# Hyena long-convolution mixer and gated feed-forward block with RMS normalisation

A Trainium2 kernel in Tile, and a series of changes to it. Each change is traced through the code, then its result is given.

The kernel normalises 1024 rows, runs eight channel blocks through projections, short and long convolutions and a gate, and projects the result back with a residual. It then applies a SiLU-gated feed-forward layer and a final norm. TensorE multiplies float32r high and low halves in three terms, and the gate and up products are formed from seven block products on quarter blocks and their sums (`T1` to `T4`, `B11`, `B21`, `B22`). Large SBUF tiles share one-slot tags, and PSUM has two tags, `mm` and `cv`, of two slots each. Around the hand-over to the feed-forward layer the PE, DVE and Activation queues keep the order of the code, and semaphores for each tile's dependences order engines, DMAs and slot reuse.

## The inputs

The reference program's inputs, by name, type and shape:

~~~text
x: float32 [1, 1024, 1024]
norm_mix: float32 [1, 1024]
norm_ffn: float32 [1, 1024]
norm_final: float32 [1024]
hy_w_in: float32 [1, 1024, 3072]
hy_b_in: float32 [1, 3072]
hy_conv_w: float32 [1, 3, 3072]
hy_conv_b: float32 [1, 3072]
hy_f_w1: float32 [1, 33, 64]
hy_f_b1: float32 [1, 64]
hy_f_w2: float32 [1, 64, 64]
hy_f_b2: float32 [1, 64]
hy_f_w3: float32 [1, 64, 64]
hy_f_b3: float32 [1, 64]
hy_f_freq: float32 [1, 64]
hy_f_wout: float32 [1, 64, 2048]
hy_decay: float32 [1, 2, 1024]
hy_skip: float32 [1, 1024]
hy_w_out: float32 [1, 1024, 1024]
hy_b_out: float32 [1, 1024]
na_w_qkv: float32 [0, 1024, 3072]
na_b_qkv: float32 [0, 3072]
na_rpb: float32 [0, 16, 15, 31]
na_w_o: float32 [0, 1024, 1024]
na_b_o: float32 [0, 1024]
ffn_w_gate: float32 [1, 1024, 2816]
ffn_w_up: float32 [1, 1024, 2816]
ffn_w_down: float32 [1, 2816, 1024]
~~~

## The kernel

This version passes the check below. Parts that the changes do not touch are left out, as marked.

~~~python
from contextlib import ExitStack
import numpy as np
import concourse.bass as bass
import concourse.tile as tile
from concourse import mybir
from concourse.masks import make_identity
from concourse._compat import with_exitstack
F32 = mybir.dt.float32
F32R = mybir.dt.float32r
AF = mybir.ActivationFunctionType
ALU = mybir.AluOpType
AX = mybir.AxisListType
D = 1024
L = 1024
F = 2816
P = 128
NB = 8
TCKW = dict(schedule_with_timeline_sim=True)
POS = (0, 1, 3, 6, 4, 5, 7, 2)
KAPPA = float(np.sqrt(0.5))
EPS = 1e-6
MAGIC = 12582912.0
INV2PI = float(np.float32(1.0 / (2.0 * np.pi)))
PI_IN = float(np.nextafter(np.float32(np.pi), np.float32(0)))
# ... lines 25 to 55 left out
def packed(inputs, const):
    def diag2(w):
        n, c = w.shape
        o = np.zeros((2 * n, 2 * c), np.float32)
        o[:n, :c] = w
        o[n:, c:] = w
        return o
    def columns(v, n):
        return np.asarray(v).reshape(n, P).T
# ... lines 65 to 70 left out
    vec = [np.tile(np.asarray(inputs[k]).reshape(64), 2)[:, None] for k in
# ... lines 72 to 89 left out
def hyena_ffn_kernel(ctx: ExitStack, tc: tile.TileContext, a: dict, out: bass.AP):
    nc = tc.nc
    V, S, G, T = nc.vector, nc.scalar, nc.gpsimd, nc.tensor
    xv = a["x"][0].rearrange("(m j) d -> m j d", j=NB)
    ov = out[0].rearrange("(m j) d -> m j d", j=NB)
    TERMS = ((0, 0), (0, 1), (1, 0))
    sb = ctx.enter_context(tc.tile_pool(name="sb", bufs=1))
    ps = ctx.enter_context(tc.tile_pool(name="ps", bufs=2, space=bass.MemoryType.PSUM))
    def mm_psum(name):
        return ps.tile([P, 1024], F32, tag="mm", name=name)
    def cv_psum(name):
        return ps.tile([P, 1024], F32, tag="cv", name=name)
    def slot(tag, name, shape=(1024,), dt=F32):
        return sb.tile([P, *shape], dt, tag=tag, name=name)
    def small(name, *shape, tag=None, bufs=1, dt=F32):
        return sb.tile([P, *shape], dt, tag=tag or name, name=name, bufs=bufs)
    def load(dst, src):
        return nc.sync.dma_start(dst, src).ins
    def split(hi, lo, src, eng=None):
        S.copy(hi, src)
        (eng or V).tensor_tensor(lo, src, hi.bitcast(F32), ALU.subtract)
    u2 = [
        [slot(f"u{part}{th}", f"u{part}{th}", (NB, 512), F32R) for th in range(2)]
        for part in "hl"
    ]
    def gemm(pt, w, k, first, last, halves=(0, 1)):
# ... lines 116 to 124 left out
    def low_dma(hi, lo, src):
        S.activation(lo, hi.bitcast(F32), AF.Copy, scale=-1.0)
        G.dma_start(lo.bitcast(F32), src, accum_op=ALU.add)
    def split_dma(hi, lo, src):
        S.copy(hi, src)
        low_dma(hi, lo, src)
    def split_y(i, src, eng=None):
        for th in range(2):
            split(u2[0][th][:, i, :], u2[1][th][:, i, :], src[:, th * 512 : (th + 1) * 512], eng)
# ... lines 134 to 142 left out
    def rstd_of(ss, n, nm):
        w = small(nm, 32, tag=f"rs{n}", bufs=2)
        rt, r0, q = (w[:, i * n : (i + 1) * n] for i in range(3))
        S.activation(rt, ss, AF.Sqrt, bias=epst)
        return ss, rt, r0, q
    def rstd_rest(ss, rt, r0, q):
        V.reciprocal(r0, rt)
        V.scalar_tensor_tensor(q, ss, EPS, r0, ALU.add, ALU.mult)
        V.scalar_tensor_tensor(q, q, -0.5, r0, ALU.mult, ALU.mult)
        V.scalar_tensor_tensor(r0, q, 1.5, r0, ALU.add, ALU.mult)
        return r0
    w_raw, w_hl = {}, {}
    w_count = [0]
    def w_load(n, tag="wt"):
        wt = slot(tag, f"wt{n}", (NB, P))
        load(wt, a["hy_w_in"][0][:, n * P : (n + 1) * P].rearrange("(k p) c -> p k c", p=P))
        w_raw[n] = wt
    def w_high(n, tag=None):
        whl = slot(tag or f"whl{w_count[0] % 2}", f"whl{n}", (2, NB, P), F32R)
        w_count[0] += 1
        S.copy(whl[:, 0], w_raw[n])
        w_hl[n] = whl[:, 0], whl[:, 1]
    def w_low(n):
        low_dma(*w_hl[n], w_raw.pop(n))
    def w_split(n):
        w_high(n)
        w_low(n)
    z_psum = {}
    def project(n, ks, halves=(0, 1)):
        if n not in z_psum:
            z_psum[n] = mm_psum(f"z{n}")
        for k in ks:
            gemm(z_psum[n], [x[:, k, :] for x in w_hl[n]], k, k == 0, k == NB - 1, halves)
# ... lines 176 to 220 left out
    def idle_products(n):
        for _ in range(n):
            T.transpose(idle[:, 0:P], ident, ident)
    def spread_weight():
        for h in range(2):
            c = slice(h * 512, (h + 1) * 512)
            pt = cv_psum(f"gain{h}")
            T.matmul(pt[:, 0:512], rows[0:1, 1, 0:P], rows[0:1, 0, c], start=True, stop=True)
            V.tensor_scalar(gmix[:, c], pt[:, 0:512], 1.0, None, ALU.mult)
    xns, tps = {}, {}
    def square(j):
        S.activation(
            slot("sT", f"jk{j}"), xs[j], AF.Square, scale=1.0 / 32.0, accum_out=sums[:, j : j + 1]
        )
    rs = {}
    roots = {}
    def root(j, n=1):
        roots[j] = rstd_of(sums[:, j : j + n], n, f"ra{j}")
    def rstd(j, n=1):
        r = rstd_rest(*roots.pop(j))
        for q in range(n):
            rs[j + q] = r[:, q : q + 1]
    def scaled(j):
        xn = xns[j] = slot(("s0", "s1", "xz", "vz")[j % 4], f"xn{j}")
        V.scalar_tensor_tensor(xn, xs[j], rs[j], gmix, ALU.mult, ALU.mult)
    def turn_in(j):
        pt = (mm_psum if j in (0, 2) else cv_psum)(f"tp{j}")
        for k in range(NB):
            T.transpose(pt[:, k * P : (k + 1) * P], xns[j][:, k * P : (k + 1) * P], ident)
        tps[j] = pt.rearrange("p (k m) -> p k m", k=NB)
    def u_of(part, j):
        return u2[part][j // 4][:, :, j % 4 * P : (j % 4 + 1) * P]
    def u_high(j):
        S.copy(u_of(0, j), tps[j])
    def u_low(j):
        V.tensor_tensor(u_of(1, j), tps[j], u_of(0, j).bitcast(F32), ALU.subtract)
# ... lines 257 to 265 left out
    def half(t, li):
        return t[:, li // 2, li % 2 * 512 : (li % 2 + 1) * 512]
# ... lines 268 to 276 left out
    def mlp_turns(li):
        ar = half(ark, li)
        V.tensor_scalar(ar, mlp_psum[li][:, 0:512], cols2[:, li + 1 : li + 2], turn, ALU.add, ALU.mult)
    def mlp_wrap(li):
        ar, kq = half(ark, li), half(ark, 3)
        V.tensor_scalar(kq, ar, MAGIC, None, ALU.add)
        V.scalar_tensor_tensor(ar, kq, MAGIC, ar, ALU.subtract, ALU.subtract)
    def mlp_sin(li):
        S.activation(half(hnn, li), half(ark, li), AF.Sin, scale=-2.0 * PI_IN)
    def both_mm():
        pm = mlp_psum[3] = cv_psum("pboth")
        for h in range(2):
            T.matmul(pm[:, h * 512 : (h + 1) * 512], both[:, h], half(hnn, 2), start=True, stop=True)
    def hs_parts():
        for h in range(2):
            c = slice(h * 512, (h + 1) * 512)
            pm = mlp_psum[3][:, c]
            S.copy(hs[:, c], pm)
            V.tensor_tensor(hs[64:128, c], pm[64:128], hs[64:128, c].bitcast(F32), ALU.subtract)
# ... lines 296 to 308 left out
    yd = ctx.enter_context(tc.tile_pool(name="yd", bufs=1, space=bass.MemoryType.DRAM))
    xb = yd.tile([P, NB, 1024], F32, tag="xb", name="xb")
    ydram = [yd.tile([P, 1024], F32, tag=f"yd{i}", name=f"yd{i}") for i in range(NB - 2)]
    def weights_of(n):
        return (cols[:, 24 + 24 * i + n : 25 + 24 * i + n] for i in range(3))
    def conv_base(z, n):
        _, w1_, _ = weights_of(n)
        S.activation(z, z_psum[n], AF.Identity, bias=beta[:, n : n + 1], scale=w1_)
    def conv_rest(z, n):
        w0, _, w2_ = weights_of(n)
# ... lines 319 to 329 left out
    def tap_buf():
        if not tap_bufs:
            two = slot("gg0", "taps", (2, 1024))
            tap_bufs.extend([two[:, 0], two[:, 1], slot("ct_g", "tap2")])
        n_tap[0] += 1
        return tap_bufs[(n_tap[0] - 1) % 3]
    second = {}
    def conv_dma(z, n, between=None):
        w0, _, w2_ = weights_of(n)
        pt = z_psum.pop(n)
        ta, tb = tap_buf(), tap_buf()
        S.activation(ta[:, 128:1024], pt[:, 0:896], AF.Copy, scale=w0)
        S.activation(ta[:, 1:128], pt[:, 896:1023], AF.Copy, scale=w0)
        S.copy(ta[:, 0:1], edge[:, n, 0:1])
        G.dma_start(z, ta, accum_op=ALU.add)
        if between:
            between()
        S.activation(tb[:, 0:896], pt[:, 128:1024], AF.Copy, scale=w2_)
        S.activation(tb[:, 896:1023], pt[:, 1:128], AF.Copy, scale=w2_)
        S.copy(tb[:, 1023:1024], edge[:, n, 1:2])
        second[n] = z, tb
    def second_tap(n):
        z, tb = second.pop(n)
        G.dma_start(z, tb, accum_op=ALU.add)
    def ab_tiles(tag, nm):
        ab = slot(tag, nm + "ab", (2, 2, 4, P))
        return ab[:, 0], ab[:, 1]
    def butterfly(av, bv, o, nm, packed=False):
# ... lines 358 to 365 left out
        cc = ct[:, 0:4].rearrange("p (r q) c -> p r q c", r=2)
        uu, vv = ct[:, 4:6], ct[:, 6:8]
        d0, d1 = (3, 2) if packed else (2, 3)
        d1s = av[:, ::-1, d1]
        b2s = bv[:, ::-1, b2]
        steps = [
            (cc, av[:, :, 0:2], a23, ALU.add),
            (a23, av[:, :, 0:2], a23, ALU.subtract),
            (uu, bv[:, :, 1], bv[:, :, b3], om),
            (vv, bv[:, :, 1], bv[:, :, b3], op_),
            (o[:, :, 0], cc[:, :, 0], cc[:, :, 1], ALU.add),
# ... lines 377 to 380 left out
            (af[:, 1:5:3], bv[:, :, 0], b2s, ALU.subtract),
            (bf[:, 0:6:5], uu, vv[:, ::-1], ALU.add),
            (bf[:, 1:5:3], uu, vv[:, ::-1], ALU.subtract),
        ]
        for n, (dst, x, y, op) in enumerate(steps):
# ... lines 386 to 391 left out
    def run(steps, n=None):
        for x in steps:
            if x == n:
                return
    def first_level(pt, av, bv, r):
        ar, br = (t[:, r].rearrange("p j c -> p (j c)") for t in (av, bv))
        S.copy(br, pt[:, 512:1024])
        V.tensor_tensor(ar, pt[:, 0:512], br, ALU.add)
        V.tensor_tensor(br, pt[:, 0:512], br, ALU.subtract)
    F_ = {}
    fwq = slot("fwq", "fwq", (2, 2, 2, P), F32R)
    class Filter:
# ... lines 404 to 413 left out
        def ready(f):
            i = f.i
            f.fwh, f.fwl = fwq[:, i % 2, 0], fwq[:, i % 2, 1]
            S.copy(f.fwh, f.fw)
            S.activation(f.dc, f.dc, AF.Abs)
            f.hw = slot("hw", f"hw{i}", (NB, 2, P))
        def window(f, j):
            S.activation(f.hw[:, j], f.dc, AF.Exp, scale=negt[:, j : j + 1])
        def low(f):
            V.tensor_tensor(f.fwl, f.fw, f.fwh.bitcast(F32), ALU.subtract)
        def windows(f):
            f.ready()
            f.low()
            for j in range(NB):
                f.window(j)
# ... lines 429 to 439 left out
        def taps(f):
            for hf in range(2):
                hv = f.hw[:, 4 * hf : 4 * hf + 4].rearrange("p j h c -> p (j h c)")
                V.tensor_tensor(hv, f.ph[hf], hv, ALU.mult)
            V.memset(f.hw[0:1, 0, 1, :], 0.0)
# ... lines 445 to 454 left out
        def first(f, r):
            if r == 0:
                f.av, f.bv = ab_tiles("ab_g", f"g{f.i}")
            first_level(f.pg[r], f.av, f.bv, r)
        def butterfly(f):
            f.gg = slot("gg1", f"gg{f.i}", (2, NB, P))
            return butterfly(f.av, f.bv, f.gg, f"g{f.i}")
        def absolute(f):
            f.hv = f.hw.rearrange("p j h c -> p (j h c)")
            S.activation(f.hv, f.hv, AF.Abs)
        def norm(f):
            f.l1 = l1s[:, f.i % 2]
            for n in (1024, 512, 256):
                V.tensor_tensor(f.hv[:, 0:n], f.hv[:, 0:n], f.hv[:, n : 2 * n], ALU.add)
            V.tensor_tensor(f.l1, f.hv[:, 0:128], f.hv[:, 128:256], ALU.add)
# ... lines 470 to 473 left out
    def x1_base(b):
        z = blocks[b]
        z.xz = slot("xz", f"xz{b}")
        conv_base(z.xz, 8 + b)
    def x1_rest(b):
        conv_rest(blocks[b].xz, 8 + b)
    def v_conv(b, between=None):
        z = blocks[b]
        z.vz = slot("vz", f"vz{b}")
        conv_base(z.vz, 16 + b)
        conv_dma(z.vz, 16 + b, between)
# ... lines 485 to 492 left out
    def signal(b):
        z = blocks[b]
        z.s = slot(f"s{b % 2}", f"sig{b}")
        V.tensor_tensor(z.s, z.vz, z.xz, ALU.mult)
    def turn_signal(b):
        z = blocks[b]
        z.pst = cv_psum(f"pst{b}")
        for j in range(NB):
            T.transpose(z.pst[:, j * P : (j + 1) * P], z.s[:, j * P : (j + 1) * P], ident)
    def turned_signal(b):
        z = blocks[b]
        z.sT = slot("sT", f"sT{b}", (NB, P))
        S.copy(z.sT.rearrange("p j c -> p (j c)"), z.pst)
# ... lines 506 to 515 left out
    def forward_first(b, r):
        z = blocks[b]
        if r == 0:
            z.av, z.bv = ab_tiles("ab_d", f"s{b}")
        first_level(z.pp[r], z.av, z.bv, r)
    def forward_rest(b):
        z = blocks[b]
        z.ss = slot("ss", f"ss{b}", (2, NB, P))
        return butterfly(z.av, z.bv, z.ss, f"s{b}")
    def pointwise(b):
        z, gg = blocks[b], F_[b].gg
        z.cr = slot("cr", f"cr{b}", (2, NB, P))
        V.tensor_tensor(z.cr, z.ss[:, 0:1].broadcast_to([P, 2, NB, P]), gg[:, ::-1], ALU.mult)
        V.tensor_tensor(z.ss[:, 0], z.ss[:, 1], gg[:, 0], ALU.mult)
        V.scalar_tensor_tensor(z.ss[:, 1], z.ss[:, 1], -1.0, gg[:, 1], ALU.mult, ALU.mult)
        V.tensor_tensor(z.cr, z.cr, z.ss, ALU.add)
# ... lines 532 to 547 left out
    def skip_scale(b):
        s = blocks[b].s
        S.activation(s, s, AF.Copy, scale=cols2[:, 4 + b : 5 + b])
    def scale_of(b):
        z = blocks[b]
        z.rn = small(f"rn{b}", 1, tag="rn", bufs=2)
        V.reciprocal(z.rn, z.pn[:, 0:1])
    def finish(b):
        z = blocks[b]
        if not hasattr(z, "rn"):
            scale_of(b)
        V.scalar_tensor_tensor(z.s, z.py, z.rn, z.s, ALU.mult, ALU.add)
# ... lines 560 to 566 left out
    def x_plus_bias(j):
        load(xb[:, j], xv[:, j, :])
    def add_bias(j):
        G.dma_start(xb[:, j], a["hy_b_out"].partition_broadcast(P)[:, 0, :], accum_op=ALU.add)
    def first_half(n, ti):
        piece(n, 0, 512, ti)
# ... lines 573 to 681 left out
    conv_params()
    F_[0].low()
    hs_parts()
    z0 = blocks[0]
# ... lines 686 to 767 left out
    def wo_load(h, q, tag):
        raw = wo_raw[h, q] = slot(tag, f"wo{h}{q}", (2, 512))
        load(raw, wo[:, 2 * q : 2 * q + 2, h * 512 : (h + 1) * 512])
    def wo_split(h, q):
        hl = slot(wo_slots[h][q], f"wohl{h}{q}", (2, 2, 512), F32R)
        split_dma(hl[:, 0], hl[:, 1], wo_raw.pop((h, q)))
        wos[h][q] = hl[:, 0], hl[:, 1]
    yrs = {}
    def y_load(k, t):
        yrs[k] = t
        load(t, ydram[k])
    def y_high(k):
        for th in range(2):
            S.copy(u2[0][th][:, k, :], yrs[k][:, th * 512 : (th + 1) * 512])
    def y_low(k):
        for th in range(2):
            low_dma(u2[0][th][:, k, :], u2[1][th][:, k, :], yrs[k][:, th * 512 : (th + 1) * 512])
    def out_mm(o, h, j, k, terms=range(len(TERMS))):
        th, m = divmod(j, 4)
        for ti in terms:
            yi, wi = TERMS[ti]
            T.matmul(
                o,
                u2[yi][th][:, k, m * P : (m + 1) * P],
                wos[h][k // 2][wi][:, k % 2, :],
                start=(k == 0 and ti == 0),
                stop=(k == NB - 1 and ti == len(TERMS) - 1),
            )
    PAIRS = [(j, j + 4) for j in range(4)]
    po = []
    def out_part(m, ks, terms=range(len(TERMS))):
        for k in ks:
            for q, j in enumerate(PAIRS[m]):
                out_mm(po[m][:, q * 512 : (q + 1) * 512], 0, j, k, terms)
    x1_tags = ("x0", "s0", "xz", "sT", "ct_g", "ct_d", "s1", "vz")
    x1 = {}
    def x1_load(j):
        x1[j] = slot(x1_tags[j], f"x1{j}")
        load(x1[j], xb[:, j])
    b, f = NB - 1, F_[NB - 1]
    f.taps_mm()
    x1_base(b)
    f.taps()
    project(b, (0, 1))
    second_tap(b - 1)
    wo_load(0, 0, "wt")
    wo_split(0, 0)
    y_load(0, slot("hs", "yr0"))
    x1_rest(b)
    signal(b)
    wo_load(0, 1, "xz")
    wo_load(0, 2, "wt")
    y_load(1, slot("ct_g", "yr1"))
    f.spectrum_mm()
    f.first(0)
    turn_signal(b)
    f.first(1)
    turned_signal(b)
    project(b, (2,))
    steps = f.butterfly()
    run(steps, 4)
    wo_split(0, 1)
    forward_mm(b)
    forward_first(b, 0)
    forward_first(b, 1)
    project(b, range(3, NB))
    run(steps)
    y_load(2, slot("fwd2", "yr2"))
    y_load(3, slot("sT", "yr3"))
    wo_split(0, 2)
    f.absolute()
    skip_scale(b - 1)
    f.norm()
    inverse_mm(b - 1)
    scale_of(b - 1)
    x0_conv(b, True)
    wo_load(0, 3, "xz")
    yr45 = slot("whl1", "yr45", (2, 1024))
    y_load(4, yr45[:, 0])
    y_load(5, yr45[:, 1])
    wo_load(1, 0, "wt")
    po += [mm_psum("po00"), mm_psum("po01"), cv_psum("po02")]
    for k in range(6):
        y_high(k)
        y_low(k)
        for m in range(3):
            out_part(m, (k,), (0, 1))
    wo_split(0, 3)
    run(forward_rest(b))
    pointwise(b)
    for k in range(6):
        for m in range(3):
            out_part(m, (k,), (2,))
    finish(b - 1)
    gate(b - 1)
    wo_split(1, 0)
    x1_load(4)
    gffn = slot("fwd2", "gffn")
    load(gffn, a["norm_ffn"].partition_broadcast(P)[:, 0, :])
    x1_load(2)
    x1_load(3)
    wo_load(1, 1, "whl1")
    x1_load(0)
    x1_load(1)
    inverse(b)
    skip_scale(b)
    wo_load(1, 2, "wt")
    wo_load(1, 3, "hs")
    wo_split(1, 1)
    x1_load(5)
    out_part(0, (6,), (0, 2))
    out_part(1, (6,), (0, 2))
    out_part(0, (6,), (1,))
    inverse_mm(b)
    out_part(1, (6,), (1,))
    out_part(2, (6,))
    finish(b)
    gate(b)
    wo_split(1, 2)
    x1_load(7)
    x1_load(6)
    po.append(cv_psum("po03"))
    out_part(3, range(7))
    wo_split(1, 3)
    S.sqrt(warm, ones)
    NF = F // P
    NP = NF // 2
    HD = [yd.tile([P, NP, 512], F32, tag=f"hd{i}", name=f"hd{i}") for i in range(7)]
    X1D = [yd.tile([P, 1024], F32, tag=f"xd{j}", name=f"xd{j}") for j in range(NB)]
    wg, wu, wd = a["ffn_w_gate"][0], a["ffn_w_up"][0], a["ffn_w_down"][0]
    def store(dst, src):
        G.dma_start(dst, src)
    sq2a = small("sq2", NB, 2)
    sq2 = [sq2a[:, j] for j in range(NB)]
    def x1_half(j, h, o):
        c = slice(h * 512, (h + 1) * 512)
        V.tensor_tensor(x1[j][:, c], x1[j][:, c], o, ALU.add)
        S.activation(
            slot("junk", f"jq{j}{h}", (512,)),
            x1[j][:, c],
            AF.Square,
            scale=1.0 / 32.0,
            accum_out=sq2[j][:, h : h + 1],
        )
        load(X1D[j][:, c], x1[j][:, c])
    for m in range(4):
        out_part(m, (NB - 1,))
        for q, j in enumerate(PAIRS[m]):
            x1_half(j, 0, po[m][:, q * 512 : (q + 1) * 512])
    hyena.close()
    tops, rqs = {}, {}
    def t_op(nm, hi_tag, lo_tags):
        hi = slot(hi_tag, f"{nm}h", (4, 512), F32R)
        if len(lo_tags) == 1:
            lo = [slot(lo_tags[0], f"{nm}l", (4, 512), F32R)]
        else:
            lo = [slot(t, f"{nm}l{i}", (2, 512), F32R) for i, t in enumerate(lo_tags)]
        tops[nm] = (hi, lo)
    def norm_begin(j):
        w = rqs[j] = small(f"rq{j}", 32, tag="rs1", bufs=2)
        V.scalar_tensor_tensor(w[:, 0:1], sq2[j][:, 1:2], EPS, sq2[j][:, 0:1], ALU.add, ALU.add)
        S.sqrt(w[:, 1:2], w[:, 0:1])
    def norm_end(j):
        sc, rt, r0, q = (rqs[j][:, i : i + 1] for i in range(4))
        V.reciprocal(r0, rt)
        V.scalar_tensor_tensor(q, sc, -0.5, r0, ALU.mult, ALU.mult)
        V.tensor_tensor(q, q, r0, ALU.mult)
        V.scalar_tensor_tensor(r0, q, 1.5, r0, ALU.add, ALU.mult)
        for h in range(2):
            d = x1[j][:, h * 512 : (h + 1) * 512]
            V.scalar_tensor_tensor(d, d, r0, gffn[:, h * 512 : (h + 1) * 512], ALU.mult, ALU.mult)
    def normed(j):
        norm_begin(j)
        norm_end(j)
    def turned(j):
        pt = cv_psum(f"tp{j}")
        for k in range(NB):
            T.transpose(pt[:, k * P : (k + 1) * P], x1[j][:, k * P : (k + 1) * P], ident)
        return pt.rearrange("p (k m) -> p k m", k=NB)
    def cols_of(m):
        return slice(m * P, (m + 1) * P)
    def top_left(m, pt):
        ms = cols_of(m)
        S.copy(u2[0][0][:, :, ms], pt)
        S.copy(x1[m].rearrange("p (k m) -> p k m", k=NB), pt)
        return lambda: V.tensor_tensor(
            u2[1][0][:, :, ms], pt, u2[0][0][:, :, ms].bitcast(F32), ALU.subtract
        )
    class Right:
        def __init__(t, m, pt):
            t.m, t.ms, t.pt = m, cols_of(m), pt
            if m < 3:
                tt = slot("inv", f"tt{m}", (4, 4, P))
                t.t3, t.t2, t.t1, t.t4 = (tt[:, i] for i in range(4))
            else:
                ta, tb = slot("s1", "tta", (2, 4, P)), slot("xz", "ttb", (2, 4, P))
                t.t3, t.t2, t.t1, t.t4 = ta[:, 0], ta[:, 1], tb[:, 0], tb[:, 1]
            t.left = x1[m].rearrange("p (i k m) -> p i k m", i=2, k=4)
            t.b12, t.b22 = pt[:, 0:4], pt[:, 4:8]
        def sums12(t):
            S.copy(t.t3, t.b12)
            V.tensor_tensor(t.t1, t.b12, t.left[:, 0], ALU.subtract)
            V.tensor_tensor(t.t2, t.b22, t.t1, ALU.subtract)
        def sum3(t):
            V.tensor_tensor(t.t3, t.b22, t.t3, ALU.subtract)
        def sum4(t):
            V.tensor_tensor(t.t4, t.left[:, 1], t.t2, ALU.subtract)
        def high(t, nm):
            S.copy(tops[nm][0][:, :, t.ms], t.src(nm))
        def src(t, nm):
            return {"T1": t.t1, "T2": t.t2, "T3": t.t3}[nm]
        def low(t, nm, eng):
            hi, lo = tops[nm]
            n = 4 // len(lo)
            for x, l in enumerate(lo):
                ks = slice(x * n, (x + 1) * n)
                if eng is None:
                    low_dma(hi[:, ks, t.ms], l[:, :, t.ms], t.src(nm)[:, ks])
                else:
                    eng.tensor_tensor(
                        l[:, :, t.ms], t.src(nm)[:, ks], hi[:, ks, t.ms].bitcast(F32), ALU.subtract
                    )
        def part(t, nm, eng):
            t.high(nm)
            t.low(nm, eng)
        def t4_high(t):
            S.copy(u2[0][1][:, 0:4, t.ms], t.t4)
        def t4_low(t, eng):
            hi, lo = (u2[x][1][:, 0:4, t.ms] for x in range(2))
            if eng is None:
                low_dma(hi, lo, t.t4)
            else:
                eng.tensor_tensor(lo, t.t4, hi.bitcast(F32), ALU.subtract)
        def b22_high(t):
            S.copy(u2[0][1][:, 4:8, t.ms], t.b22)
        def b22_low(t):
            V.tensor_tensor(
                u2[1][1][:, 4:8, t.ms], t.b22, u2[0][1][:, 4:8, t.ms].bitcast(F32), ALU.subtract
            )
    def top_sums(m, pt):
        t = Right(m, pt)
        t.sums12()
        t.sum3()
        t.part("T2", V)
        t.sum4()
        t.part("T3", G)
        t.part("T1", G)
        t.t4_high()
        t.t4_low(G)
        t.b22_high()
        return t.b22_low
    def b_op(nm):
        if nm in tops:
            hi, lo = tops[nm]
            n = 4 // len(lo)
            return lambda k: (hi[:, k, :], lo[k // n][:, k % n, :])
        th, k0 = {"B11": (0, 0), "B21": (0, 4), "B22": (1, 4), "T4": (1, 0)}[nm]
        return lambda k: (u2[0][th][:, k0 + k, :], u2[1][th][:, k0 + k, :])
    OPS = ("fwd2", "vz", "s1", "sT", "xz")
    RAW = ("x0", "ct_g", "s0", "ct_d")
    n_op, n_raw, n_unit = [0], [0], [0]
    def w_op(nm, src):
        t = slot(OPS[n_op[0] % len(OPS)], nm, (2, 4, P), F32R)
        n_op[0] += 1
        split(t[:, 0], t[:, 1], src)
        return t
    class Unit:
        def __init__(u, i, w, nm):
            u.nm, u.early = f"{nm}{i}", {}
            raw = []
            for kh in range(2):
                r = slot(RAW[n_raw[0] % 4], f"{nm}r{i}{kh}", (4, 256))
                n_raw[0] += 1
                load(
                    r,
                    w[kh * 512 : (kh + 1) * 512, i * 256 : (i + 1) * 256].rearrange(
                        "(k p) f -> p k f", p=P
                    ),
                )
                raw.append(r)
            u.a11, u.a21 = raw[0][:, :, 0:P], raw[0][:, :, P : 2 * P]
            u.a12, u.a22 = raw[1][:, :, 0:P], raw[1][:, :, P : 2 * P]
        def begin(u, early=False):
            n = n_unit[0] % 2
            n_unit[0] += 1
            u.s_tag = ("ab_d", "ss")[n]
            if not early:
                u.sum_tiles()
            u.uu = slot(("gg1", "hw")[n], f"{u.nm}u", (3, 512))
            ab, u.dc = mm_psum(f"{u.nm}ab"), cv_psum(f"{u.nm}dc")
            u.pa, u.pb, u.pd, u.pc = ab[:, 0:512], ab[:, 512:1024], u.dc[:, 0:512], u.dc[:, 512:1024]
        def sum_tiles(u):
            t = slot(u.s_tag, f"{u.nm}s", (4, 4, P))
            u.s = [t[:, q] for q in range(4)]
        def split_sum_tiles(u):
            ta, tb = slot("fwq", f"{u.nm}sa", (2, 4, P)), slot(u.s_tag, f"{u.nm}sb", (2, 4, P))
            u.s = [ta[:, 0], ta[:, 1], tb[:, 0], tb[:, 1]]
        def product(u, pt, x, src, bn, first, t=None, ks=range(4)):
            t = w_op(f"{u.nm}{x}", src) if t is None else t
            b = b_op(bn)
            for k in ks:
                for ti, (wi, ui) in enumerate(TERMS):
                    T.matmul(
                        pt,
                        t[:, wi, k, :],
                        b(k)[ui],
                        start=first and k == 0 and ti == 0,
                        stop=k == 3 and ti == len(TERMS) - 1,
                        skip_group_check=not first,
                    )
        def p1(u, t=None):
            u.product(u.pa, "a", u.a11, "B11", True, t)
        def p1_out(u):
            S.copy(u.uu[:, 0], u.pa)
        def p2(u, t=None, ks=range(4)):
            u.product(u.pa, "b", u.a12, "B21", False, t, ks)
        def sum1(u):
            V.tensor_tensor(u.s[0], u.a21, u.a22, ALU.add)
        def sum2(u):
            V.tensor_tensor(u.s[1], u.s[0], u.a11, ALU.subtract)
        def sums(u):
            u.sum1()
            u.sum2()
        def sum3(u):
            V.tensor_tensor(u.s[2], u.a11, u.a21, ALU.subtract)
        def sum4(u):
            V.tensor_tensor(u.s[3], u.a12, u.s[1], ALU.subtract)
        def middle(u, early=False):
            if not early:
                u.product(u.pb, "f", u.s[1], "T2", True)
                V.tensor_tensor(u.uu[:, 1], u.uu[:, 0], u.pb, ALU.add)
                u.sum3()
                u.product(u.pc, "g", u.s[2], "T3", True)
            V.tensor_tensor(u.uu[:, 2], u.uu[:, 1], u.pc, ALU.add)
            u.product(u.pd, "e", u.s[0], "T1", True)
        def end_products(u, out):
            V.tensor_tensor(out[:, 2], u.uu[:, 2], u.pd, ALU.add)
            u.product(u.pc, "d", u.a22, "T4", False, u.early.get("d"))
            u.product(u.pd, "c", u.s[3], "B22", False)
        def end_sums(u, out):
            u2b = u.uu[:, 1:2].broadcast_to([P, 2, 512])
            V.tensor_tensor(out[:, 0:2], u2b, u.dc.rearrange("p (q c) -> p q c", q=2), ALU.add)
        def end(u, out, early=False):
            if not early:
                u.sum4()
            u.end_products(out)
            u.end_sums(out)
    seq = (0, 4, 1, 5, 2, 3, 6, 7)
    turns, late = {}, []
    def turn(j):
        turns[j] = turned(j)
    def post(j):
        late.append(top_left(j, turns[j]) if j < 4 else top_sums(j % 4, turns[j]))
    def post_late():
        while late:
            late.pop(0)()
    def early_op(t, src):
        split_dma(t[:, 0], t[:, 1], src)
        return t
    with tc.manual_schedule(
        engines={mybir.EngineType.PE, mybir.EngineType.DVE, mybir.EngineType.Activation}
    ):
        pts = {}
        for n, j in enumerate(seq):
            if n % 4 < 2:
                pts[n % 2] = mm_psum(f"po1{n}")
            hf = n // 2 % 2
            o = pts[n % 2][:, hf * 512 : (hf + 1) * 512]
            for k in range(NB):
                out_mm(o, 1, j, k)
            if n == 1:
                t_op("T1", "ab_g", ("gg0",))
                t_op("T2", "cr", ("fwd01",))
                t_op("T3", "whl1", ("hs", "wt"))
            if 1 <= n <= 6:
                turn(seq[n - 1])
            if n == 7:
                turn(6)
                pq = slot("ss", "pq", (2, 2, 4, P), F32R)
                early_op(pq[:, 0], ug.a12)
                S.copy(pq[:, 1, 0], uu_.a12)
            x1_half(j, 1, o)
            if n < 7:
                post_late()
                if n == 6:
                    ug.sum2()
                normed(j)
            if 1 <= n <= 6:
                post(seq[n - 1])
            if n == 3:
                ug = Unit(0, wg, "wg")
            if n == 4:
                uu_ = Unit(0, wu, "wu")
                pre = slot("whl0", "pre", (2, 2, 4, P), F32R)
                early_op(pre[:, 0], ug.a11)
            if n == 5:
                early_op(pre[:, 1], uu_.a11)
                ug.s_tag = "ab_d"
                ug.split_sum_tiles()
                ug.sum1()
            if n == 6:
                post_late()
        ug.begin(True)
        uu_.begin(True)
        ug.sum3()
        norm_begin(7)
        low_dma(pq[:, 1, 0], pq[:, 1, 1], uu_.a12)
        r6 = Right(2, turns[6])
        r6.sums12()
        norm_end(7)
        r6.high("T2")
        r6.b22_high()
        r6.high("T1")
        r6.low("T1", None)
        ug.p1(pre[:, 0])
        uu_.p1(pre[:, 1])
        r6.sum3()
        r6.low("T2", V)
        ug.p1_out()
        ug.early = {"f": w_op("wg0f", ug.s[1])}
        turn(7)
        r6.sum4()
        r6.high("T3")
        r6.low("T3", None)
        r6.b22_low()
        r7 = Right(3, turns[7])
        r7.sums12()
        r6.t4_high()
        r6.t4_low(None)
        uu_.p1_out()
        r7.sum3()
        ug.p2(pq[:, 0])
        uu_.p2(pq[:, 1], (0, 1))
        r7.part("T2", V)
        ug.early["g"] = w_op("wg0g", ug.s[2])
        r7.part("T3", V)
        r7.part("T1", V)
        r7.sum4()
        ug.early["e"] = w_op("wg0e", ug.s[0])
        ug.product(ug.pb, "f", None, "T2", True, ug.early["f"])
        r7.t4_high()
        r7.b22_high()
        r7.t4_low(V)
        V.tensor_tensor(ug.uu[:, 1], ug.uu[:, 0], ug.pb, ALU.add)
        r7.b22_low()
        ug.product(ug.pc, "g", None, "T3", True, ug.early["g"])
        uu_.p2(pq[:, 1], (2, 3))
        V.tensor_tensor(ug.uu[:, 2], ug.uu[:, 1], ug.pc, ALU.add)
        ug.product(ug.pd, "e", None, "T1", True, ug.early["e"])
        ug.early["d"] = w_op("wg0d", ug.a22)
        ug.sum4()
        uu_.sum_tiles()
        uu_.sums()
        uu_.early["f"] = w_op("wu0f", uu_.s[1])
        ug.early["c"] = w_op("wg0c", ug.s[3])
        uu_.sum3()
        uu_.early["g"] = w_op("wu0g", uu_.s[2])
        g0 = slot("inv", "g0", (4, 512))
        ug.product(ug.pc, "d", None, "T4", False, ug.early["d"])
        V.tensor_tensor(g0[:, 3], ug.uu[:, 2], ug.pd, ALU.add)
        uu_.product(uu_.pb, "f", None, "T2", True, uu_.early["f"])
        S.activation(g0[:, 0], ug.pa, AF.Silu)
        uu_.sum4()
        V.tensor_tensor(uu_.uu[:, 1], uu_.uu[:, 0], uu_.pb, ALU.add)
        ug.product(ug.pd, "c", None, "B22", False, ug.early["c"])
        ug.end_sums(g0[:, 1:4])
        uu_.product(uu_.pc, "g", None, "T3", True, uu_.early["g"])
    held = []
    def pair(i, ug=None, uu_=None):
        early = ug is not None
        g = g0 if early else slot("inv", f"g{i}", (4, 512))
        if not early:
            ug = Unit(i, wg, "wg")
            ug.begin()
            ug.p1()
            ug.p1_out()
            ug.sums()
            ug.middle()
            ug.p2()
            S.activation(g[:, 0], ug.pa, AF.Silu)
            ug.end(g[:, 1:4])
        S.activation(g[:, 1:4], g[:, 1:4], AF.Silu)
        if not early:
            uu_ = Unit(i, wu, "wu")
            uu_.begin()
            uu_.p1()
            uu_.p1_out()
            uu_.sums()
            uu_.middle()
            uu_.p2()
        else:
            uu_.middle(True)
        uc = slot("whl0", f"uc{i}", (3, 512))
        V.tensor_tensor(g[:, 0], g[:, 0], uu_.pa, ALU.mult)
        uu_.end(uc, early)
        V.tensor_tensor(g[:, 1:4], g[:, 1:4], uc, ALU.mult)
        inner(i, g, store)
    def inner(i, g, put):
        a11, a21, a12, a22 = (g[:, q] for q in range(4))
        sx = slot("whl0", f"sx{i}", (3, 512))
        put(HD[0][:, i, :], a11)
        put(HD[1][:, i, :], a12)
        put(HD[3][:, i, :], a22)
        V.tensor_tensor(sx[:, 0], a21, a22, ALU.add)
        V.tensor_tensor(a21, a11, a21, ALU.subtract)
        V.tensor_tensor(sx[:, 1], sx[:, 0], a11, ALU.subtract)
        V.tensor_tensor(sx[:, 2], a12, sx[:, 1], ALU.subtract)
        put(HD[4][:, i, :], sx[:, 0])
        put(HD[5][:, i, :], sx[:, 1])
        put(HD[6][:, i, :], a21)
        put(HD[2][:, i, :], sx[:, 2])
    def last_pair(i):
        g = slot("inv", f"g{i}", (4, 512))
        ug, uu = Unit(i, wg, "wg"), Unit(i, wu, "wu")
        ug.begin()
        uu.begin()
        ug.p1()
        ug.p1_out()
        ug.sums()
        tf = w_op(f"{ug.nm}f", ug.s[1])
        uu.p1()
        uu.p1_out()
        ug.product(ug.pb, "f", None, "T2", True, tf)
        V.tensor_tensor(ug.uu[:, 1], ug.uu[:, 0], ug.pb, ALU.add)
        ug.sum3()
        ug.product(ug.pc, "g", ug.s[2], "T3", True)
        V.tensor_tensor(ug.uu[:, 2], ug.uu[:, 1], ug.pc, ALU.add)
        ug.p2()
        S.activation(g[:, 0], ug.pa, AF.Silu)
        ug.product(ug.pd, "e", ug.s[0], "T1", True)
        uu.sums()
        uu.product(uu.pb, "f", uu.s[1], "T2", True)
        V.tensor_tensor(uu.uu[:, 1], uu.uu[:, 0], uu.pb, ALU.add)
        ug.end(g[:, 1:4])
        S.activation(g[:, 1:4], g[:, 1:4], AF.Silu)
        uu.sum3()
        uu.product(uu.pc, "g", uu.s[2], "T3", True)
        V.tensor_tensor(uu.uu[:, 2], uu.uu[:, 1], uu.pc, ALU.add)
        uu.p2()
        V.tensor_tensor(g[:, 0], g[:, 0], uu.pa, ALU.mult)
        uu.product(uu.pd, "e", uu.s[0], "T1", True)
        uc = slot("whl0", f"uc{i}", (3, 512))
        uu.end(uc)
        V.tensor_tensor(g[:, 1:4], g[:, 1:4], uc, ALU.mult)
        inner(i, g, lambda *x: held.append(x))
    ctx.enter_context(tc.manual_schedule(engines={mybir.EngineType.SP}))
    for i in range(NP - 1):
        pair(i, *((ug, uu_) if i == 0 else ()))
    with tc.manual_schedule(engines={mybir.EngineType.PE}):
        last_pair(NP - 1)
    wds = []
    for t, n in (
        ("cr", 1), ("fwd01", 1), ("whl1", 1), ("ab_g", 1), ("gg0", 1), ("uh0", 2), ("ul0", 2), ("uh1", 2),
    ):
        tl = slot(t, f"wd{len(wds)}", (n, 4, 512))
        wds += [tl[:, q] for q in range(n)]
    B11, B12, B21, B22 = range(4)
    behind = []
    def load_quad(x, i, put=load):
        f, d = divmod(x, 2)
        put(wds[i][:, x], wd[i * 256 + f * P : i * 256 + (f + 1) * P, d * 512 : (d + 1) * 512])
    y1t = slot("ul1", "y1t", (4, 1024))
    y1 = [y1t[:, j] for j in range(4)]
    def load_y1(r, c, put=load):
        for q in range(4):
            j, cs = 4 * r + q, slice(c * 512, (c + 1) * 512)
            put(y1[j][:, cs], X1D[j][:, cs])
# ... lines 1335 to 1344 left out
    SETS = (
# ... lines 1346 to 1350 left out
    HRAW = ("hs", "wt", "fwd2", "s1")
    n_b = [0]
    BATCH = [(i, min(2, NP - i)) for i in range(0, NP, 2)]
    def hi_lo(tags, nm):
        if len(tags) == 1:
            t = slot(tags[0], nm, (2, 2, 512), F32R)
            return t[:, 0], t[:, 1]
        return tuple(slot(t, nm + t, (2, 512), F32R) for t in tags)
# ... lines 1359 to 1406 left out
    def four(fn, nm):
        ts = [fn(f"{nm}{x}") for x in range(2)]
        return [ts[q // 2][:, q % 2 * 512 : (q % 2 + 1) * 512] for q in range(4)]
    def add(dst, x, y):
        V.tensor_tensor(dst, x, y, ALU.add)
    def into(banks, r, c, then=None):
        def done(q):
            d = y1[4 * r + q][:, c * 512 : (c + 1) * 512]
            add(d, d, banks[q])
            if then:
                then(q)
        return done
    def wq(x):
        return lambda i: wds[i][:, x]
    def less(dst, x, y):
        def src(i):
            w = wds[i]
            V.tensor_tensor(w[:, dst], w[:, x], w[:, y], ALU.subtract)
            return w[:, dst]
        return src
    sqs = small("sqs", 8)
    def square(j, c, e):
        S.activation(
            slot("junk", f"jf{j}{c}", (512,)),
            y1[j][:, c * 512 : (c + 1) * 512],
            AF.Square,
            scale=1.0 / 32.0,
            accum_out=e,
        )
    def right(j):
        d = y1[j][:, 512:1024]
        square(j, 1, sqs[:, j : j + 1])
        V.tensor_tensor(d, d, gfin[:, 512:1024], ALU.mult)
    def scale(j):
        w = small(f"rf{j}", 5, tag="rsf", bufs=2)
        e, sc, rt, r0, q = (w[:, i : i + 1] for i in range(5))
        square(j, 0, e)
        V.scalar_tensor_tensor(sc, e, EPS, sqs[:, j : j + 1], ALU.add, ALU.add)
        S.sqrt(rt, sc)
        V.reciprocal(q, rt)
        V.scalar_tensor_tensor(q, sc, q, rt, ALU.mult, ALU.add)
        V.reciprocal(r0, q)
        a, b = y1[j][:, 0:512], y1[j][:, 512:1024]
        S.activation(b, b, AF.Copy, scale=r0)
        V.scalar_tensor_tensor(a, a, r0, gfin[:, 0:512], ALU.mult, ALU.mult)
        (S if j == NB - 1 else nc.sync).dma_start(ov[:, j, 512:1024], b)
        load(ov[:, j, 0:512], a)
# ... lines 1454 to 1465 left out
    def later(*x):
        behind.append(lambda: store(*x))
# ... lines 1468 to 1475 left out
    by = four(cv_psum, "bz")
    product2("p2", by, 1, wq(B21), True, into(by, 0, 0, scale))
    product2("p4", bx, 3, less(B21, B21, B12), False, into(bx, 1, 0, lambda q: scale(4 + q)), 3)
_INS = [
    "x", "norm_mix", "norm_ffn", "norm_final", "hy_w_in", "hy_f_wout", "hy_decay", "hy_w_out",
    "hy_b_out", "ffn_w_gate", "ffn_w_up", "ffn_w_down",
]
def kernel(**inputs):
# ... lines 1484 to 1491 left out
    for name, arr in data.items():
        key = f"in_{name}_dram"
        arrays[key] = arr
        args[name] = nc.dram_tensor(
            key, arr.shape, mybir.dt.from_np(arr.dtype), kind="ExternalInput"
        ).ap()
    out = nc.dram_tensor("out_0_dram", (1, L, D), F32, kind="ExternalOutput").ap()
# ... lines 1499 to 1503 left out
~~~

## The check

Each version is built for the chip and then run in the instruction-level simulator with its race detector on. The run must end, and the outputs must be finite and agree with the reference within bounds. A version can fail by a data race (a PSUM bank conflict among them), a semaphore race, a deadlock, NaN or inf, wrong values, a read of memory that it has not written, or a refusal by the build. The simulator fills memory that was never written with NaN and refuses most reads of bytes that still belong to an earlier tile. Tile gives a tile its slot at its first write; tiles of one tag take their slots in the order in which the code first writes them, while other ready work may be reordered; a deadlock over slots is found when the kernel is built.

## Change 1, to the kernel above

~~~diff
--- before.py
+++ after.py
@@ -889,6 +889,7 @@
     po.append(cv_psum("po03"))
     out_part(3, range(7))
     wo_split(1, 3)
+    S.activation(gffn, gffn, AF.Copy, scale=2.0)
     S.sqrt(warm, ones)
     NF = F // P
     NP = NF // 2
@@ -929,10 +930,9 @@
         S.sqrt(w[:, 1:2], w[:, 0:1])
     def norm_end(j):
         sc, rt, r0, q = (rqs[j][:, i : i + 1] for i in range(4))
-        V.reciprocal(r0, rt)
-        V.scalar_tensor_tensor(q, sc, -0.5, r0, ALU.mult, ALU.mult)
-        V.tensor_tensor(q, q, r0, ALU.mult)
-        V.scalar_tensor_tensor(r0, q, 1.5, r0, ALU.add, ALU.mult)
+        V.reciprocal(q, rt)
+        V.scalar_tensor_tensor(q, sc, q, rt, ALU.mult, ALU.add)
+        V.reciprocal(r0, q)
         for h in range(2):
             d = x1[j][:, h * 512 : (h + 1) * 512]
             V.scalar_tensor_tensor(d, d, r0, gffn[:, h * 512 : (h + 1) * 512], ALU.mult, ALU.mult)
@@ -964,10 +964,14 @@
                 t.t3, t.t2, t.t1, t.t4 = ta[:, 0], ta[:, 1], tb[:, 0], tb[:, 1]
             t.left = x1[m].rearrange("p (i k m) -> p i k m", i=2, k=4)
             t.b12, t.b22 = pt[:, 0:4], pt[:, 4:8]
-        def sums12(t):
+        def copy3(t):
             S.copy(t.t3, t.b12)
+        def sums2(t):
             V.tensor_tensor(t.t1, t.b12, t.left[:, 0], ALU.subtract)
             V.tensor_tensor(t.t2, t.b22, t.t1, ALU.subtract)
+        def sums12(t):
+            t.copy3()
+            t.sums2()
         def sum3(t):
             V.tensor_tensor(t.t3, t.b22, t.t3, ALU.subtract)
         def sum4(t):
@@ -1147,6 +1151,8 @@
                 early_op(pq[:, 0], ug.a12)
                 S.copy(pq[:, 1, 0], uu_.a12)
             x1_half(j, 1, o)
+            if n == 5:
+                early_op(pre[:, 0], ug.a11)
             if n < 7:
                 post_late()
                 if n == 6:
@@ -1159,7 +1165,6 @@
             if n == 4:
                 uu_ = Unit(0, wu, "wu")
                 pre = slot("whl0", "pre", (2, 2, 4, P), F32R)
-                early_op(pre[:, 0], ug.a11)
             if n == 5:
                 early_op(pre[:, 1], uu_.a11)
                 ug.s_tag = "ab_d"
@@ -1189,26 +1194,29 @@
         r6.sum4()
         r6.high("T3")
         r6.low("T3", None)
+        uu_.p1_out()
+        ug.p2(pq[:, 0])
+        uu_.p2(pq[:, 1], (0, 1))
+        r7 = Right(3, turns[7])
+        r7.sums2()
+        r7.high("T2")
+        r7.copy3()
+        r7.low("T2", V)
+        r7.sum3()
+        ug.early["g"] = w_op("wg0g", ug.s[2])
+        r7.part("T3", V)
         r6.b22_low()
-        r7 = Right(3, turns[7])
-        r7.sums12()
+        r7.high("T1")
         r6.t4_high()
         r6.t4_low(None)
-        uu_.p1_out()
-        r7.sum3()
-        ug.p2(pq[:, 0])
-        uu_.p2(pq[:, 1], (0, 1))
-        r7.part("T2", V)
-        ug.early["g"] = w_op("wg0g", ug.s[2])
-        r7.part("T3", V)
-        r7.part("T1", V)
+        r7.low("T1", V)
+        ug.product(ug.pb, "f", None, "T2", True, ug.early["f"])
+        V.tensor_tensor(ug.uu[:, 1], ug.uu[:, 0], ug.pb, ALU.add)
         r7.sum4()
         ug.early["e"] = w_op("wg0e", ug.s[0])
-        ug.product(ug.pb, "f", None, "T2", True, ug.early["f"])
         r7.t4_high()
         r7.b22_high()
         r7.t4_low(V)
-        V.tensor_tensor(ug.uu[:, 1], ug.uu[:, 0], ug.pb, ALU.add)
         r7.b22_low()
         ug.product(ug.pc, "g", None, "T3", True, ug.early["g"])
         uu_.p2(pq[:, 1], (2, 3))
~~~

The change rewrites the reciprocal root in `norm_end`, scales `gffn` by 2, moves `early_op(pre[:, 0], ug.a11)` to n == 5, and reorders the `r6`/`r7` steps around `copy3` and `sums2`. Two things are to be checked: whether `r0` times the scaled `gffn` equals the inverse root times the weights, and whether the reordered fixed queues can all advance with `s1`, `xz` and `cv` freed before each next first write.

`norm_begin` leaves `sc` as the mean square plus `EPS` and `rt` as its root. `V.reciprocal(q, rt)` gives 1/rt, the next line gives sc/rt + rt, twice the root, and `V.reciprocal(r0, q)` gives half the inverse root. The doubling of `gffn` stands after its load and before all eight `norm_end` calls, with a dependence on each side, so 0.5 × 2 leaves inverse root times weights.

`tta` needs `s1`, whose holder `x1[6]` is last read by `turn(6)` at n == 7. `ttb` needs `xz`, held by `x1[2]`, last read by `r6.sum4()`, ahead of `r7.sums2()` on VectorE. On `cv`, `tp7` follows `tp3`, drained at n == 6; `ug.dc` follows `tp6`, last read by `r6.b22_low()`; `uu_.dc` follows `tp7`, last read by `r7.b22_low()`.

`wg0e` takes `s1` after `r7.sum4()` has read `t.t2`, and `wu0f` takes `xz` after `r7.t4_low(V)`. `r7.copy3()` fills `t.t3` before `r7.sum3()`. `pre`, now first written at n == 5, is still filled ahead of its reader `ug.p1(pre[:, 0])` after the loop. Each of these waits points to an earlier line, so the queues advance.

Verdict: it passes the check.

Result: the version passed the check.

## Change 2, to the kernel above

~~~diff
--- before.py
+++ after.py
@@ -889,6 +889,7 @@
     po.append(cv_psum("po03"))
     out_part(3, range(7))
     wo_split(1, 3)
+    S.activation(gffn, gffn, AF.Copy, scale=2.0)
     S.sqrt(warm, ones)
     NF = F // P
     NP = NF // 2
~~~

The change adds an in-place ScalarE copy that multiplies `gffn` by 2.0, placed after `wo_split(1, 3)` and before `S.sqrt(warm, ones)`. Two things are to be checked: whether the scaling of `gffn` falls after its load and before its first read in `norm_end`, and whether `r0` times `gffn` there still equals the inverse root times the `norm_ffn` weights.

`load(gffn, ...)` fills the tile, the new line rewrites it in place, and the first reader is `norm_end`, reached through `normed(j)` at n == 0. The code has them in that order, and the dependences on `gffn` order load, scaling and read. All eight row blocks therefore read the doubled weights.

`norm_end` sets `r0` to 1/rt, forms `q` as -0.5 · sc · r0 · r0, which is close to -0.5, and stores (q + 1.5) · r0. That is the full inverse root, with no factor of one half. The last line then writes x1 · r0 · 2g, so the feed-forward input is twice what it should be.

Gate a and up value b both double: silu(2a) · 2b is 4 · σ(2a)/σ(a) times silu(a) · b, a factor of 4 near a = 0. The residual does not follow: `x1_half` stores `x1` to `X1D` before `normed` runs, and `into` adds the down product to that unscaled `y1`. The row norm in `scale` cannot undo a changed ratio of the two parts, so the outputs are wrong.

Verdict: it gives wrong values.

Result: the version gave wrong values.

~~~text
output 0 (1, 1024, 1024): relative error 9.892e-02 (under 2e-2 is asked for); farthest at (0, 359, 339): -6.788084506988525 for -13.36833667755127
~~~

## Change 3, to the kernel above

~~~diff
--- before.py
+++ after.py
@@ -1147,6 +1147,8 @@
                 early_op(pq[:, 0], ug.a12)
                 S.copy(pq[:, 1, 0], uu_.a12)
             x1_half(j, 1, o)
+            if n == 5:
+                early_op(pre[:, 0], ug.a11)
             if n < 7:
                 post_late()
                 if n == 6:
~~~

The change adds a call `early_op(pre[:, 0], ug.a11)` at n == 5, after `x1_half(j, 1, o)`, and keeps the call at n == 4. Two things are to be checked: whether the low half of `pre[:, 0]` ends with `ug.a11` added exactly once to the negated high half, and whether `pre` and the raw tile behind `ug.a11` still own their slots at n == 5.

Each `early_op` runs `split_dma`: `S.copy(hi, src)`, then `S.activation(lo, hi.bitcast(F32), AF.Copy, scale=-1.0)`, then `G.dma_start(lo.bitcast(F32), src, accum_op=ALU.add)`. The low half thus goes through -hi, a11 - hi, -hi, a11 - hi. The second activation overwrites bytes that the first DMA writes, so it waits for that DMA's completion; the Trainium skill's page "DMA: Bandwidth & Descriptors" says that an accumulate reads its destination and writes it later, and that its semaphore is what orders another access. The first DMA needs only the raw load and n == 4 work, all earlier. `ug.a11` is added once to a fresh base.

`pre` takes `whl0` with the n == 4 copy, and its reader `ug.p1(pre[:, 0])` stands after the loop, so the slot is held at n == 5. `ug.a11` lies in `x0`, entry 0 of `RAW`. `ug.sum2()` at n == 6 and `ug.sum3()` after the loop still read it, and the two early units use entries 0 to 3, so `x0` next goes to `Unit(1, wg)` in `pair`.

Verdict: it passes the check.

Result: the version passed the check.
